# A change to a kernel

A Trainium2 kernel in Tile. Each change is traced through the code before it is run; then its result is given, and at the end why.

## The inputs

From the reference program:

~~~python
D_MODEL = 2048
BATCH = 1
SEQ = 256
DEPTH = 1
D_MLSTM = D_MODEL // 2
N_MLSTM_HEADS = 4
DV_HEAD = D_MLSTM // N_MLSTM_HEADS
DQK_HEAD = DV_HEAD // 2
D_QK = N_MLSTM_HEADS * DQK_HEAD
MLSTM_CHUNK = 128
CONV_WIDTH = 4
D_GMLP = D_MODEL - D_MLSTM
N_GMLP_GROUPS = 8
GMLP_GROUP = D_GMLP // N_GMLP_GROUPS
SPATIAL_CHUNK = 128
D_FF = 5632
N_SUBLAYERS = 3
N_MOD = 3
EPS = 1e-6
D_IN = 2 * D_QK + 2 * D_MLSTM + 2 * N_MLSTM_HEADS + 2 * D_GMLP
SPLITS = tuple(np.cumsum([D_QK, D_QK, D_MLSTM, D_MLSTM, N_MLSTM_HEADS, N_MLSTM_HEADS, D_GMLP])[:].tolist())
kernel_name = "hymba_style_mlstm_gmlp_macaron_adaln"
_first_inputs = setup_inputs
_narrow_inputs = setup_inputs
~~~

The reference program's inputs, by name, type and shape:

~~~text
x: float32 [1, 256, 2048]
c: float32 [1, 2048]
w_ada: float32 [1, 2048, 18432]
b_ada: float32 [1, 18432]
g_pre: float32 [1, 3, 2048]
g_post: float32 [1, 3, 2048]
w_ff_gate: float32 [1, 2, 2048, 5632]
w_ff_up: float32 [1, 2, 2048, 5632]
w_ff_down: float32 [1, 2, 5632, 2048]
w_in: float32 [1, 2048, 5128]
conv_w: float32 [1, 4, 1024]
conv_b: float32 [1, 1024]
b_igate: float32 [1, 4]
b_fgate: float32 [1, 4]
g_mhnorm: float32 [1, 4, 256]
gmlp_ln_g: float32 [1, 1024]
gmlp_ln_b: float32 [1, 1024]
w_spatial: float32 [1, 8, 128, 128]
b_spatial: float32 [1, 8, 128]
w_out: float32 [1, 2048, 2048]
~~~

## The kernel

This version passes the check below.

~~~python
from contextlib import ExitStack
import concourse.bass as bass
import concourse.tile as tile
from concourse import mybir
from concourse.masks import make_identity
from concourse._compat import with_exitstack
F32 = mybir.dt.float32
F32R = mybir.dt.float32r
AF = mybir.ActivationFunctionType
ALU = mybir.AluOpType
AX = mybir.AxisListType
P = 128
D = 2048
S = 256
NT = S // P
NK = D // P
FF = 5632
FB = 512
NBLK = FF // FB
EPS = 1e-6
H = 4
DV = 256
DM = 1024
BIG = 1.0e30
Q0, K0, V0, O0, G0, U0, GV0 = 0, 512, 1024, 2048, 3072, 3080, 4104
@with_exitstack
def tile_layer(
    ctx: ExitStack,
    tc: tile.TileContext,
    x, c, w_ada, b_ada, g_pre, g_post, w_ff_gate, w_ff_up, w_ff_down, w_in,
    conv_w, conv_b, b_igate, b_fgate, g_mhnorm, gmlp_ln_g, gmlp_ln_b,
    w_spatial, b_spatial, w_out, out,
):
    nc = tc.nc
    x, out, c = x[0], out[0], c[0]
    w_ada, b_ada, g_pre, g_post = w_ada[0], b_ada[0], g_pre[0], g_post[0]
    w_ff_gate, w_ff_up, w_ff_down = w_ff_gate[0], w_ff_up[0], w_ff_down[0]
    w_in, w_out, conv_w, conv_b = w_in[0], w_out[0], conv_w[0], conv_b[0]
    b_igate, b_fgate, g_mhnorm = b_igate[0], b_fgate[0], g_mhnorm[0]
    gmlp_ln_g, gmlp_ln_b = gmlp_ln_g[0], gmlp_ln_b[0]
    w_spatial, b_spatial = w_spatial[0], b_spatial[0]
    cpool = ctx.enter_context(tc.tile_pool(name="cpool", bufs=1))
    rawp = ctx.enter_context(tc.tile_pool(name="rawp", bufs=5))
    wsp = ctx.enter_context(tc.tile_pool(name="wsp", bufs=3))
    big = ctx.enter_context(tc.tile_pool(name="big", bufs=1))
    tp = ctx.enter_context(tc.tile_pool(name="tp", bufs=6))
    adap = ctx.enter_context(tc.tile_pool(name="adap", bufs=2))
    sm = ctx.enter_context(tc.tile_pool(name="sm", bufs=2))
    psp = ctx.enter_context(tc.tile_pool(name="psp", bufs=8, space=bass.MemoryType.PSUM))
    uid = [0]
    def nm(s):
        uid[0] += 1
        return f"{s}_{uid[0]}"
    def ps():
        return psp.tile([P, 512], F32, tag="ps", name=nm("ps"))
    def t2(shape=(P, 512), dtype=F32):
        return tp.tile(list(shape), dtype, tag="t2", name=nm("t2"))
    def small(shape, tag):
        return sm.tile(list(shape), F32, tag=tag, name=nm(tag))
    free_slots = list(range(9))
    class Half:
        def __init__(self, t):
            self.t = xt[:, t, :]
        def free(self):
            pass
    class Slot:
        def __init__(self, shape, dtype=F32):
            self.i = free_slots.pop(0)
            self.t = big.tile(list(shape), dtype, tag=f"s{self.i}", name=nm("big"))
        def free(self):
            free_slots.append(self.i)
    ident = cpool.tile([P, P], F32, name="ident")
    make_identity(nc, ident)
    ones = cpool.tile([P, P], F32, name="ones")
    nc.gpsimd.memset(ones, 1.0)
    nhalf = cpool.tile([P, 8], F32, name="nhalf")
    nc.gpsimd.memset(nhalf, -0.5)
    xt = cpool.tile([P, NT, D], F32, name="xt")
    v2r, v1r = t2((64, P)), t2((P, P))
    nc.sync.dma_start(xt[:, 0, :], x[0:P, :])
    nc.sync.dma_start(v2r[0:16], c.rearrange("(k p) -> k p", p=P))
    nc.sync.dma_start(xt[:, 1, :], x[P:2 * P, :])
    nc.sync.dma_start(v2r[16:64], g_pre.rearrange("j (k p) -> (j k) p", p=P))
    nc.sync.dma_start(v1r, b_ada[0:P * P].rearrange("(k p) -> k p", p=P))
    v1 = cpool.tile([P, P], F32, name="v1")
    v2 = cpool.tile([P, 64], F32, name="v2")
    v3 = cpool.tile([P, 48], F32, name="v3")
    cs = cpool.tile([P, NK], F32, name="cs")
    pt = ps()
    nc.tensor.transpose(pt[:, 0:64], v2r, ident[0:64, 0:64])
    nc.scalar.activation(cs, pt[:, 0:16], AF.Silu)
    nc.vector.tensor_copy(v2, pt[:, 0:64])
    pt = ps()
    nc.tensor.transpose(pt[:, 0:P], v1r, ident)
    nc.vector.tensor_copy(v1, pt[:, 0:P])
    hh = cpool.tile([P, NK, S], F32R, name="hh")
    hl = cpool.tile([P, NK, S], F32R, name="hl")
    am = cpool.tile([P, 3, NK], F32, name="am")
    bm = cpool.tile([P, 3, NK], F32, name="bm")
    gg = [None]
    last_split = [None]
    def behind(ins, other):
        if other is not None:
            tc.add_manual_dep(ins.ins, other.ins.name, mybir.DependencyInfo(
                mybir.DependencyClass.NoSync, mybir.DependencyReason.DATA), reason="order")
    def ada_sums(runs, n):
        acc = adap.tile([P, 2, 512], F32, tag="acc", name=nm("acc"))
        nk = 1024 // n
        for k0 in range(0, NK, nk):
            raw = rawp.tile([P, nk, 2, n], F32, tag="raw", name=nm("raw"))
            if runs[1] == runs[0] + n:
                nc.sync.dma_start(
                    raw.rearrange("p k r n -> p k (r n)"),
                    w_ada[k0 * P:(k0 + nk) * P, runs[0]:runs[0] + 2 * n].rearrange("(k p) n -> p k n", p=P))
            else:
                for r in range(2):
                    nc.sync.dma_start(
                        raw[:, :, r, :], w_ada[k0 * P:(k0 + nk) * P, runs[r]:runs[r] + n].rearrange(
                            "(k p) n -> p k n", p=P))
            yield acc
            first = last_split[0]
            for j in range(nk):
                k = k0 + j
                for r in range(2):
                    a = acc[:, r, 0:n]
                    if k == 0:
                        ins = nc.vector.tensor_scalar(a, raw[:, j, r, :], cs[:, 0:1], None, op0=ALU.mult)
                    else:
                        ins = nc.vector.scalar_tensor_tensor(
                            a, raw[:, j, r, :], cs[:, k:k + 1], a, op0=ALU.mult, op1=ALU.add)
                    behind(ins, first)
                    first = None
    def ada_cols(a, r, c0, n):
        sub, kind = r // 3, r % 3
        m0, m = c0 // P, n // P
        pa = ps()
        for i in range(m):
            nc.tensor.transpose(pa[:, i * P:(i + 1) * P], a[:, i * P:(i + 1) * P], ident)
        bias = v1[:, r * NK + m0:r * NK + m0 + m]
        dst = (bm if kind == 0 else am)[:, sub, m0:m0 + m]
        nc.vector.tensor_reduce(out=dst, in_=pa[:, 0:n].rearrange("p (m k) -> p m k", k=P), axis=AX.X, op=ALU.add)
        if kind == 0:
            nc.vector.tensor_tensor(out=dst, in0=dst, in1=bias, op=ALU.add)
        else:
            nc.vector.scalar_tensor_tensor(dst, dst, 1.0, bias, op0=ALU.add, op1=ALU.add)
            gp = v2[:, 16 + sub * NK + m0:16 + sub * NK + m0 + m]
            nc.vector.tensor_tensor(out=dst, in0=dst, in1=gp, op=ALU.mult)
    def ada_row(a, sub, c0):
        if gg[0] is None:
            gg[0] = Slot((P, D))
        br = t2((1, 512))
        nc.sync.dma_start(br, b_ada[(3 * sub + 2) * D + c0:(3 * sub + 2) * D + c0 + 512].unsqueeze(0))
        gpb = t2()
        nc.sync.dma_start(gpb, g_post[sub, c0:c0 + 512].partition_broadcast(P))
        nc.vector.tensor_tensor(out=a[0:1, :], in0=a[0:1, :], in1=br, op=ALU.add)
        yield
        pa = ps()
        nc.tensor.matmul(pa, ones, a, start=True, stop=True)
        nc.vector.scalar_tensor_tensor(
            gg[0].t[:, c0:c0 + 512], pa, 0.5 if sub != 1 else 1.0, gpb, op0=ALU.mult, op1=ALU.mult)
        yield
    def ada_unit(r, half):
        c0 = half * 1024
        for acc in ada_sums((r * D + c0, r * D + c0 + 512), 512):
            yield
        for i in range(2):
            if r % 3 == 2:
                pending.append(ada_row(acc[:, i, :], r // 3, c0 + i * 512))
            else:
                later(ada_cols, acc[:, i, :], r, c0 + i * 512, 512)
    class Side:
        def __init__(self, units, n_main):
            self.gens = [ada_unit(r, half) for r, half in units]
            self.rate = 8.0 * len(units) / max(1, n_main)
            self.credit = 0.0
        def step(self):
            self.credit += self.rate
            while self.credit >= 1.0 and self.gens:
                self.credit -= 1.0
                self._one()
        def _one(self):
            while self.gens:
                try:
                    next(self.gens[0])
                    return
                except StopIteration:
                    self.gens.pop(0)
        def drain(self):
            while self.gens:
                self._one()
            flush()
    side = [None]
    pending = []
    def later(fn, *args):
        def one():
            fn(*args)
            yield
        pending.append(one())
    def pump():
        while pending:
            g = pending.pop(0)
            try:
                next(g)
            except StopIteration:
                continue
            pending.insert(0, g)
            return
    def flush():
        while pending:
            pump()
    FULL = [(0, 4, 0), (4, 4, 4), (8, 4, 8), (12, 4, 12)]
    def load_w(src, k0, nk, c0, w):
        raw = rawp.tile([P, 4, 512], F32, tag="raw", name=nm("raw"))
        nc.sync.dma_start(
            raw[:, 0:nk, 0:w], src[k0 * P:(k0 + nk) * P, c0:c0 + w].rearrange("(k p) n -> p k n", p=P))
        return raw
    def split_w(rawv, slot, w, after):
        if slot is None:
            wh = wsp.tile([P, 2, 512], F32R, tag="wh", name=nm("wh"))
            wl = wsp.tile([P, 2, 512], F32R, tag="wl", name=nm("wl"))
        else:
            wh, wl = slot.t[:, 0], slot.t[:, 1]
        wh, wl = wh[:, :, 0:w], wl[:, :, 0:w]
        nc.scalar.copy(wh, rawv)
        last_split[0] = nc.vector.tensor_tensor(out=wl, in0=rawv, in1=wh.bitcast(F32), op=ALU.subtract)
        behind(last_split[0], after)
        return wh, wl
    def w_tiles(src, segs, c0, slots=(), w=512, after=None):
        i = 0
        for k0, nk, at in segs:
            raw = load_w(src, at, nk, c0, w)
            for half in range(nk // 2):
                wh, wl = split_w(raw[:, 2 * half:2 * half + 2, 0:w], slots[i] if i < len(slots) else None, w,
                                 after if i > 1 else None)
                i += 1
                for j in range(2):
                    yield k0 + half * 2 + j, wh[:, j, :], wl[:, j, :]
                pump()
            if side[0] is not None:
                side[0].step()
    def mm3(o, lh, ll, rh, rl, start, stop):
        nc.tensor.matmul(o, lh, rh, start=start, stop=False, skip_group_check=True)
        nc.tensor.matmul(o, lh, rl, start=False, stop=False, skip_group_check=True)
        nc.tensor.matmul(o, ll, rh, start=False, stop=stop, skip_group_check=True)
    def hold(src, segs, c0, w=512, after=None):
        n = sum(nk for _, nk, _ in segs) // 2
        slots = [None] * min(n, 3) + [Slot((P, 2, 2, 512), F32R) for _ in range(n - 3)]
        return list(w_tiles(src, segs, c0, slots, w, after)), slots[3:]
    def proj_t(src, c0, segs=FULL, banks=None, first=0):
        banks = banks or [ps(), ps()]
        last = segs[-1][0] + segs[-1][1] - 1
        for k, wh, wl in w_tiles(src, segs, c0):
            for m in range(4):
                o = banks[m // 2][:, (m % 2) * S:(m % 2 + 1) * S]
                mm3(o, wh[:, m * P:(m + 1) * P], wl[:, m * P:(m + 1) * P],
                    hh[:, k, :], hl[:, k, :], k == first and m % 2 == 0, k == last)
        return banks
    def tok_mm(k, wh, wl, t, bank):
        mm3(bank, hh[:, k, t * P:(t + 1) * P], hl[:, k, t * P:(t + 1) * P], wh, wl, k == 0, k == NK - 1)
    def proj_tok(src, c0, begun=None, w=512):
        banks, done = begun or ([ps(), ps()], 0)
        for k, wh, wl in w_tiles(src, FULL[done:], c0, w=w):
            for t in range(NT):
                tok_mm(k, wh, wl, t, banks[t][:, 0:w])
        return banks
    def split_act(dh, dl, src):
        nc.scalar.copy(dh, src)
        return nc.vector.tensor_tensor(out=dl, in0=src, in1=dh.bitcast(F32), op=ALU.subtract)
    def rstd_of(parts, n, width):
        ssum = small((P, 1), "ssum")
        if width > 1:
            nc.vector.tensor_reduce(out=ssum, in_=parts, axis=AX.X, op=ALU.add)
            src = ssum
        else:
            src = parts
        me = small((P, 1), "me")
        nc.vector.tensor_scalar(me, src, 1.0 / n, EPS, op0=ALU.mult, op1=ALU.add)
        r = small((P, 1), "rstd")
        nc.gpsimd.tensor_tensor(out=r, in0=me, in1=nhalf[:, 0:1], op=ALU.pow)
        return r
    def sumsq(dst, src):
        junk = t2()
        nc.scalar.activation(junk, src, AF.Square, accum_out=dst)
    def modulate(sub, k0, nk, src, n0, n1, act):
        w = n1 - n0
        hp = t2()[:, 0:nk * w].rearrange("p (k s) -> p k s", s=w)
        for j in range(nk):
            a, b = am[:, sub, k0 + j:k0 + j + 1], bm[:, sub, k0 + j:k0 + j + 1]
            sv = src[:, j * w:(j + 1) * w]
            if act:
                nc.scalar.activation(hp[:, j, :], sv, AF.Identity, bias=b, scale=a)
            else:
                nc.vector.tensor_scalar(hp[:, j, :], sv, a, b, op0=ALU.mult, op1=ALU.add)
        return split_act(hh[:, k0:k0 + nk, n0:n1], hl[:, k0:k0 + nk, n0:n1], hp)
    def x_sumsq(t):
        xp = small((P, 4), "xp")
        for q in range(4):
            sumsq(xp[:, q:q + 1], xt[:, t, q * 512:(q + 1) * 512])
        return rstd_of(xp, D, 4)
    def normed(t, q, r):
        n = t2()
        nc.vector.tensor_scalar(n, xt[:, t, q * 512:(q + 1) * 512], r, None, op0=ALU.mult)
        return n
    def to_h(sub, t, q, n, between=None):
        pn = ps()
        for j in range(4):
            nc.tensor.transpose(pn[:, j * P:(j + 1) * P], n[:, j * P:(j + 1) * P], ident)
        for i in range(0, 4, 2):
            ins = modulate(sub, q * 4 + i, 2, pn[:, i * P:], t * P, (t + 1) * P, q % 2 == 1)
            if between:
                between()
                between = None
        return ins
    def pre_norm_q(sub, q, rs, act=False):
        modulate_q(sub, q, transposed_q(q, rs), act)
    def transposed_q(q, rs):
        ns = [normed(t, q, rs[t]) for t in range(NT)]
        pns = []
        for k2 in range(2):
            pn = ps()
            for j in range(2):
                for t in range(NT):
                    nc.tensor.transpose(
                        pn[:, j * S + t * P:j * S + (t + 1) * P],
                        ns[t][:, (k2 * 2 + j) * P:(k2 * 2 + j + 1) * P], ident)
            pns.append(pn)
        return pns
    def modulate_q(sub, q, pns, act):
        for k2 in range(2):
            modulate(sub, q * 4 + k2 * 2, 2, pns[k2], 0, S, act or k2 == 1)
    def post_norm_t(y, yp, t, z3, last, xin):
        r = rstd_of(yp[t], D, 4)
        xp = small((P, 4), "xp")
        for q in range(4):
            c0 = q * 512
            nc.vector.scalar_tensor_tensor(
                xt[:, t, c0:c0 + 512], z3 if q == 3 else y[t].t[:, c0:c0 + 512], r, xin[t].t[:, c0:c0 + 512],
                op0=ALU.mult, op1=ALU.add)
            if last:
                nc.sync.dma_start(out[t * P:(t + 1) * P, c0:c0 + 512], xt[:, t, c0:c0 + 512])
            else:
                sumsq(xp[:, q:q + 1], xt[:, t, c0:c0 + 512])
        return None if last else rstd_of(xp, D, 4)
    def times_gg(y, t, q, src=None):
        ys = y[t].t[:, q * 512:(q + 1) * 512]
        z = t2() if q == 3 else ys
        nc.vector.tensor_tensor(out=z, in0=ys if src is None else src, in1=gg[0].t[:, q * 512:(q + 1) * 512], op=ALU.mult)
        return z
    def boundary(last_mm, evac, times_g, xin, y, yp, free, nxt, src=None, c0=None, w=512):
        last_mm(0)
        evac(0)
        z0 = times_g(0)
        if nxt is None:
            post_norm_t(y, yp, 0, z0, True, xin)
            last_mm(1)
            evac(1)
            z1 = times_g(1)
            post_norm_t(y, yp, 1, z1, True, xin)
            return None
        r0 = post_norm_t(y, yp, 0, z0, False, xin)
        n0 = [normed(0, q, r0) for q in range(2)]
        last_mm(1)
        for s_ in free:
            s_.free()
        banks = [ps(), ps()]
        evac(1)
        z1 = []
        ins = to_h(nxt, 0, 0, n0[0], lambda: z1.append(times_g(1)))
        kept, slots = hold(src, FULL[:2], c0, w=w, after=ins)
        to_h(nxt, 0, 1, n0[1])
        for k, wh, wl in kept:
            tok_mm(k, wh, wl, 0, banks[0][:, 0:w])
        r1 = post_norm_t(y, yp, 1, z1[0], False, xin)
        n1 = [normed(1, q, r1) for q in range(2)]
        to_h(nxt, 1, 0, n1[0])
        to_h(nxt, 1, 1, n1[1])
        for k, wh, wl in kept[:4]:
            tok_mm(k, wh, wl, 1, banks[1][:, 0:w])
        pre_norm_q(nxt, 2, (r0, r1))
        for k, wh, wl in kept[4:]:
            tok_mm(k, wh, wl, 1, banks[1][:, 0:w])
        pre_norm_q(nxt, 3, (r0, r1))
        for s_ in slots + y + xin + gg:
            s_.free()
        gg[0] = None
        return banks, 2
    def swiglu_evac(g, gb, ub):
        for i in range(2):
            sg, gt = t2(), t2()
            nc.scalar.activation(sg, gb[i], AF.Silu)
            nc.vector.tensor_tensor(out=gt, in0=sg, in1=ub[i], op=ALU.mult)
            split_act(g.t[:, 0, 2 * i:2 * i + 2, :], g.t[:, 1, 2 * i:2 * i + 2, :],
                      gt.rearrange("p (k s) -> p k s", s=S))
            yield
    def swiglu_sum(gb, ub, part):
        pv = part.t.rearrange("p k s -> p (k s)")
        gts = []
        for i in range(2):
            sg, gt = t2(), t2()
            nc.vector.tensor_tensor(out=sg, in0=pv[:, i * 512:(i + 1) * 512], in1=gb[i], op=ALU.add)
            nc.scalar.activation(sg, sg, AF.Silu)
            nc.vector.tensor_tensor(out=gt, in0=pv[:, 1024 + i * 512:1024 + (i + 1) * 512], in1=ub[i], op=ALU.add)
            nc.vector.tensor_tensor(out=gt, in0=sg, in1=gt, op=ALU.mult)
            gts.append(gt)
        part.free()
        g = Slot((P, 2, 4, S), F32R)
        for i in range(2):
            split_act(g.t[:, 0, 2 * i:2 * i + 2, :], g.t[:, 1, 2 * i:2 * i + 2, :],
                      gts[i].rearrange("p (k s) -> p k s", s=S))
        return g
    def swiglu_tok(g, gb, ub):
        gts = []
        for t in range(NT):
            sg, gt = t2(), t2()
            nc.scalar.activation(sg, gb[t], AF.Silu)
            nc.vector.tensor_tensor(out=gt, in0=sg, in1=ub[t], op=ALU.mult)
            gts.append(gt)
        yield
        for i in range(2):
            pg = ps()
            for j in range(2):
                for t in range(NT):
                    m = 2 * i + j
                    nc.tensor.transpose(pg[:, j * S + t * P:j * S + (t + 1) * P], gts[t][:, m * P:(m + 1) * P], ident)
            split_act(g.t[:, 0, 2 * i:2 * i + 2, :], g.t[:, 1, 2 * i:2 * i + 2, :],
                      pg.rearrange("p (k s) -> p k s", s=S))
            yield
    def ffn(idx, supers, begun, xin, nxt, nxt_src=None, nxt_c0=None, nxt_w=512):
        y = None
        yp = [small((P, 4), f"yp{t}") for t in range(NT)]
        def evac_y(si, q, t, bank):
            ys = y[t].t[:, q * 512:(q + 1) * 512]
            if si == 0:
                nc.scalar.copy(ys, bank)
            else:
                nc.vector.tensor_tensor(out=ys, in0=ys, in1=bank, op=ALU.add)
            if si == len(supers) - 1:
                sumsq(yp[t][:, q:q + 1], ys)
        for si, blocks in enumerate(supers):
            gs = []
            n = len(blocks)
            for b, segs, part, banks in blocks:
                if si == 0 and begun is not None and not gs:
                    gb = proj_tok(w_ff_gate[idx], b * FB, begun)
                    ub = proj_tok(w_ff_up[idx], b * FB)
                elif part is not None:
                    gb = proj_t(w_ff_gate[idx], b * FB, segs, None, segs[0][0])
                    ub = proj_t(w_ff_up[idx], b * FB, segs, None, segs[0][0])
                    flush()
                    gs.append(swiglu_sum(gb, ub, part))
                    continue
                else:
                    gb = proj_t(w_ff_gate[idx], b * FB, segs, banks and banks[0])
                    ub = proj_t(w_ff_up[idx], b * FB, segs, banks and banks[1])
                flush()
                gs.append(Slot((P, 2, 4, S), F32R))
                ev = swiglu_tok if si == 0 and begun is not None and len(gs) == 1 else swiglu_evac
                pending.append(ev(gs[-1], gb, ub))
            if y is None:
                y = [Slot((P, D)) for _ in range(NT)] if xin[0].__class__ is Half else [Half(t) for t in range(NT)]
            rows = [(4 * i, 4, 4 * b[0]) for i, b in enumerate(blocks)]
            def mms(k, wh, wl, t):
                g = gs[k // 4].t
                mm3(banks[t], g[:, 0, k % 4, t * P:(t + 1) * P], g[:, 1, k % 4, t * P:(t + 1) * P],
                    wh, wl, k == 0, k == 4 * n - 1)
            for q in range(4):
                banks = [ps(), ps()]
                if si == len(supers) - 1 and q == 2:
                    for s_ in xin:
                        s_.t
                if si == len(supers) - 1 and q == 3:
                    flush()
                    if side[0] is not None:
                        side[0].drain()
                    kept, slots = hold(w_ff_down[idx], rows, q * 512)
                    def last_mm(t):
                        for k, wh, wl in kept:
                            mms(k, wh, wl, t)
                    return boundary(last_mm, lambda t: evac_y(si, q, t, banks[t]), lambda t: times_gg(y, t, q), xin, y, yp, slots + gs,
                                    nxt, nxt_src, nxt_c0, nxt_w)
                else:
                    for k, wh, wl in w_tiles(w_ff_down[idx], rows, q * 512):
                        for t in range(NT):
                            mms(k, wh, wl, t)
                    for t in range(NT):
                        later(evac_y, si, q, t, banks[t])
                        if si == len(supers) - 1:
                            later(times_gg, y, t, q)
            if si < len(supers) - 1:
                for g in gs:
                    g.free()
    gate_up = (w_ff_gate[0], w_ff_up[0])
    rs = [x_sumsq(t) for t in range(NT)]
    def ada_pair(c0, n):
        for acc in ada_sums((D + c0, c0), n):
            yield
        for i in range(2):
            ada_cols(acc[:, i, 0:n], 1 - i, c0, n)
    pns = transposed_q(0, rs)
    for _ in ada_pair(0, 512):
        pass
    modulate_q(0, 0, pns, True)
    def spill(part, u, banks):
        for i in range(2):
            nc.scalar.copy(part.t.rearrange("p k s -> p (k s)")[:, u * 1024 + i * 512:u * 1024 + (i + 1) * 512],
                           banks[i])
            yield
    class First:
        def __init__(self):
            self.credit = 0.0
            self.rate = 0.9
            self.q = 1
            self.gen = ada_pair(512, 512)
        def step(self):
            self.credit += self.rate
            while self.credit >= 1.0 and self.gen:
                self.credit -= 1.0
                self.one()
        def one(self):
            try:
                next(self.gen)
            except StopIteration:
                pre_norm_q(0, self.q, rs, True)
                self.q += 1
                self.gen = ada_pair(self.q * 512, 512) if self.q < 4 else None
                self.one() if self.gen else None
        def until(self, q):
            while self.q <= q:
                self.one()
    first = First()
    side[0] = first
    supers = [[], [], []]
    for bs, n in (((0, 1, 2, 3, 4), 1), ((5, 6, 7), 2)):
        first.until(n - 1)
        for b in bs:
            part = Slot((P, 8, S))
            supers[0 if n == 2 else 1 if b < 4 else 2].append((b, FULL[n:], part, None))
            for u in range(2):
                pending.append(spill(part, u, proj_t(gate_up[u], b * FB, FULL[:n])))
        first.rate = 0.8
    first.until(2)
    banks = [proj_t(gate_up[u], 8 * FB, FULL[:3]) for u in range(2)]
    supers[0].insert(0, (8, FULL[3:], None, banks))
    first.until(3)
    flush()
    supers[2] += [(b, FULL, None, None) for b in (9, 10)]
    side[0] = Side([(r, i) for r in (3, 4, 6, 2) for i in range(2)], 88)
    class Reload:
        def __init__(self, t):
            self.slot = None
            self.t_ = t
        @property
        def t(self):
            if self.slot is None:
                self.slot = Slot((P, D))
                nc.sync.dma_start(self.slot.t, x[self.t_ * P:(self.t_ + 1) * P, :])
            return self.slot.t
        def free(self):
            self.slot.free()
    xin = [Reload(t) for t in range(NT)]
    blocks = [(4718, 410), (4308, 410), (3896, 412), (3484, 412), (G0, 412)]
    begun = ffn(0, supers, None, xin, 1, w_in, *blocks[0])
    side[0] = None
    mix_side = Side([(r, i) for r in (5, 7) for i in range(2)], 46)
    v3r = t2((48, P))
    nc.sync.dma_start(v3r[0:32], conv_w.rearrange("j (k p) -> (j k) p", p=P))
    nc.sync.dma_start(v3r[32:40], conv_b.rearrange("(k p) -> k p", p=P))
    nc.sync.dma_start(v3r[40:48], b_spatial)
    pt = ps()
    nc.tensor.transpose(pt[:, 0:48], v3r, ident[0:48, 0:48])
    nc.vector.tensor_copy(v3, pt[:, 0:48])
    lng = Slot((P, 2, DM))
    nc.sync.dma_start(lng.t[:, 0, :], gmlp_ln_g.partition_broadcast(P))
    nc.sync.dma_start(lng.t[:, 1, :], gmlp_ln_b.partition_broadcast(P))
    wst_s = Slot((P, 8, P))
    wst = wst_s.t
    wspr = Slot((P, 8, P))
    nc.sync.dma_start(wspr.t, w_spatial.rearrange("g t s -> t g s"))
    for i in range(2):
        pw = ps()
        for j in range(4):
            nc.tensor.transpose(pw[:, j * P:(j + 1) * P], wspr.t[:, i * 4 + j, :], ident)
        nc.scalar.copy(wst[:, i * 4:i * 4 + 4, :], pw.rearrange("p (g t) -> p g t", t=P))
    nc.gpsimd.affine_select(out=wst, in_=wst, pattern=[[0, 8], [1, P]], compare_op=ALU.is_ge,
                            fill=0.0, base=0, channel_multiplier=-1)
    wspr.free()
    gbias = cpool.tile([P, 8], F32, name="gbias")
    nc.sync.dma_start(gbias[:, 0:4], b_igate.partition_broadcast(P))
    nc.sync.dma_start(gbias[:, 4:8], b_fgate.partition_broadcast(P))
    gv = Slot((P, NT, DM))
    gu = Slot((P, NT, DM))
    gx = cpool.tile([P, NT, 8], F32, name="gx")
    def part_of(c0, w, lo, n):
        a, b = max(c0, lo), min(c0 + w, lo + n)
        return (a - c0, b - c0, a - lo, b - lo) if a < b else None
    def gated_norm(t):
        st = small((P, 2, 6), "bst")
        for i in range(2):
            nc.vector.bn_stats(out=st[:, i, :], in_=gv.t[:, t, i * 512:(i + 1) * 512])
        mv = small((P, 2), "bmv")
        nc.vector.bn_aggr(out=mv, in_=st)
        ve = small((P, 1), "bve")
        nc.vector.tensor_scalar(ve, mv[:, 1:2], EPS, None, op0=ALU.add)
        r = small((P, 1), "brs")
        nc.gpsimd.tensor_tensor(out=r, in0=ve, in1=nhalf[:, 0:1], op=ALU.pow)
        yield
        for i in range(2):
            gvs = gv.t[:, t, i * 512:(i + 1) * 512]
            nc.vector.tensor_scalar(gvs, gvs, mv[:, 0:1], r, op0=ALU.subtract, op1=ALU.mult)
            nc.vector.tensor_tensor(out=gvs, in0=gvs, in1=lng.t[:, 0, i * 512:(i + 1) * 512], op=ALU.mult)
            nc.vector.tensor_tensor(out=gvs, in0=gvs, in1=lng.t[:, 1, i * 512:(i + 1) * 512], op=ALU.add)
            yield
    for i, (c0, w) in enumerate(blocks):
        banks = proj_tok(w_in, c0, begun if i == 0 else None, w)
        side[0] = mix_side
        for t in range(NT):
            for lo, dst in ((GV0, gv), (U0, gu)):
                pt_ = part_of(c0, w, lo, DM)
                if pt_:
                    nc.scalar.activation(dst.t[:, t, pt_[2]:pt_[3]], banks[t][:, pt_[0]:pt_[1]], AF.Gelu_apprx_tanh)
            pt_ = part_of(c0, w, G0, 8)
            if pt_:
                nc.vector.tensor_tensor(out=gx[:, t, :], in0=banks[t][:, 0:8], in1=gbias, op=ALU.add)
        if i == 2:
            for t in range(NT):
                pending.append(gated_norm(t))
    flush()
    lng.free()
    ea = cpool.tile([P, NT, 4], F32, name="ea")
    lf = cpool.tile([P, NT, 4], F32, name="lf")
    ai = cpool.tile([P, NT, 4], F32, name="ai")
    a0b = cpool.tile([P, 4], F32, name="a0b")
    mprev = cpool.tile([P, 4], F32, name="mprev")
    em = cpool.tile([P, 8], F32, name="em")
    pp_s = Slot((P, 13, P))
    pp = pp_s.t[:, 0:12, :].rearrange("p (h a) l -> p h a l", a=3)
    umask = pp_s.t[:, 12, :]
    nc.gpsimd.affine_select(out=umask, in_=ones, pattern=[[1, P]], compare_op=ALU.is_ge,
                            fill=0.0, base=0, channel_multiplier=-1)
    def gates():
        nc.vector.scalar_tensor_tensor(ea, gx[:, :, 4:8], -1.0, gx[:, :, 4:8], op0=ALU.mult, op1=ALU.max)
        nc.scalar.activation(ea, ea, AF.Exp, scale=-1.0)
        nc.scalar.activation(ea, ea, AF.Ln, bias=1.0)
        nc.vector.tensor_scalar(lf, gx[:, :, 4:8], 0.0, None, op0=ALU.min)
        nc.vector.tensor_tensor(out=lf, in0=lf, in1=ea, op=ALU.subtract)
        yield
        dus = []
        for t in range(NT):
            du = t2()
            nc.vector.tensor_tensor(
                out=du.rearrange("p (h l) -> p h l", l=P), in0=umask.unsqueeze(1).to_broadcast([P, 4, P]),
                in1=lf[:, t, :].unsqueeze(2).to_broadcast([P, 4, P]), op=ALU.mult)
            dus.append(du)
        yield
        pb = ps()
        nc.tensor.matmul(pb[:, 0:8], umask, lf.rearrange("p t h -> p (t h)"), start=True, stop=True)
        nc.vector.tensor_tensor(out=ai, in0=gx[:, :, 0:4], in1=pb[:, 0:8].rearrange("p (t h) -> p t h", h=4),
                                op=ALU.subtract)
        dis = []
        for t in range(NT):
            di = t2()
            nc.vector.tensor_tensor(
                out=di.rearrange("p (h l) -> p h l", l=P), in0=ident.unsqueeze(1).to_broadcast([P, 4, P]),
                in1=ai[:, t, :].unsqueeze(2).to_broadcast([P, 4, P]), op=ALU.mult)
            dis.append(di)
        yield
        for t in range(NT):
            pbr, par = ps(), ps()
            nc.tensor.matmul(pbr, ones, dus[t], start=True, stop=True)
            nc.tensor.matmul(par, ones, dis[t], start=True, stop=True)
            ar, br, mr = t2(), t2(), t2()
            nc.scalar.copy(ar, par)
            nc.scalar.copy(br, pbr)
            yield
            for h in range(H):
                sl = slice(h * P, (h + 1) * P)
                nc.vector.tensor_tensor_scan(mr[:, sl], ar[:, sl], ar[:, sl],
                                             0.0 if t == 0 else mprev[:, h:h + 1], op0=ALU.max, op1=ALU.max)
            br3 = br.rearrange("p (h l) -> p h l", l=P)
            mr3 = mr.rearrange("p (h l) -> p h l", l=P)
            mm_ = t2()
            nc.gpsimd.affine_select(out=mm_.rearrange("p (h l) -> p h l", l=P), in_=mr3,
                                    pattern=[[0, 4], [1, P]], compare_op=ALU.is_ge, fill=BIG,
                                    base=0, channel_multiplier=-1)
            if t == 0:
                nc.vector.tensor_tensor(out=mprev, in0=br3[:, :, P - 1], in1=mr3[:, :, P - 1], op=ALU.add)
                nc.vector.tensor_tensor(out=a0b, in0=ai[:, 0, :], in1=br3[:, :, P - 1], op=ALU.add)
            mt = t2()
            nc.vector.tensor_tensor(out=mt, in0=mr, in1=br, op=ALU.add)
            for h in range(H):
                sl = slice(h * P, (h + 1) * P)
                nc.scalar.activation(pp[:, h, 2 * t, :], mm_[:, sl], AF.Exp, bias=ai[:, t, h:h + 1], scale=-1.0)
                if t == 1:
                    nc.scalar.activation(pp[:, h, 1, :], mr[:, sl], AF.Exp, bias=a0b[:, h:h + 1], scale=-1.0)
            yield
            pe = ps()
            for h in range(H):
                nc.tensor.transpose(pe[:, h * P:(h + 1) * P], mt[:, h * P:(h + 1) * P], ident)
            nc.scalar.activation(em[:, t * 4:t * 4 + 4], pe.rearrange("p (h l) -> p h l", l=P)[:, :, 0], AF.Exp,
                                 scale=-1.0)
            yield
    cat = [None] * 4
    def to_cat(src, base, k2):
        pc = ps()
        for j in range(2):
            k = k2 * 2 + j
            for t in range(NT):
                nc.tensor.transpose(pc[:, j * S + t * P:j * S + (t + 1) * P], src.t[:, t, k * P:(k + 1) * P], ident)
        split_act(cat[base].t[:, k2 * 2:k2 * 2 + 2, :], cat[base + 1].t[:, k2 * 2:k2 * 2 + 2, :],
                  pc.rearrange("p (k s) -> p k s", s=S))
    def spatial():
        for i in range(2):
            for t in range(NT):
                pz = ps()
                for j in range(4):
                    g = i * 4 + j
                    nc.tensor.matmul(pz[:, j * P:(j + 1) * P], wst[:, g, :], gv.t[:, t, g * P:(g + 1) * P],
                                     start=True, stop=True)
                for j in range(4):
                    g = i * 4 + j
                    us = gu.t[:, t, g * P:(g + 1) * P]
                    nc.vector.scalar_tensor_tensor(us, pz[:, j * P:(j + 1) * P], v3[:, 40 + g:41 + g], us,
                                                   op0=ALU.add, op1=ALU.mult)
                yield
        gv.free()
        wst_s.free()
        cat[2], cat[3] = Slot((P, 8, S), F32R), Slot((P, 8, S), F32R)
        for k2 in range(4):
            to_cat(gu, 2, k2)
            yield
        gu.free()
    qk = Slot((P, 8, S))
    def conv(i, banks):
        for m in range(4):
            ch = i * 4 + m
            srcp = banks[m // 2][:, (m % 2) * S:(m % 2 + 1) * S]
            dst = qk.t[:, ch, :]
            nc.vector.tensor_scalar(dst, srcp, v3[:, 24 + ch:25 + ch], v3[:, 32 + ch:33 + ch],
                                    op0=ALU.mult, op1=ALU.add)
            for j in (2, 1, 0):
                sh = 3 - j
                nc.vector.scalar_tensor_tensor(
                    dst[:, sh:S], srcp[:, 0:S - sh], v3[:, j * 8 + ch:j * 8 + ch + 1], dst[:, sh:S],
                    op0=ALU.mult, op1=ALU.add)
            nc.scalar.activation(dst, dst, AF.Silu)
            if m % 2:
                yield
    pending.append(gates())
    pending.append(spatial())
    for i in range(2):
        banks = proj_t(w_in, i * 512)
        pending.insert(0, conv(i, banks))
    vv = Slot((P, NT, DM))
    def v_half(i):
        banks = proj_tok(w_in, V0 + i * 512)
        for t in range(NT):
            nc.scalar.copy(vv.t[:, t, i * 512:(i + 1) * 512], banks[t])
    v_half(0)
    flush()
    sps = []
    def scores():
        for h in range(H):
            pS = ps()
            nc.tensor.matmul(pS[:, 0:S], qk.t[:, 4 + h, 0:P], qk.t[:, h, :], start=True, stop=True)
            nc.tensor.matmul(pS[:, S:S + P], qk.t[:, 4 + h, P:S], qk.t[:, h, P:S], start=True, stop=True)
            sp = t2((P, 384))
            nc.vector.scalar_tensor_tensor(
                sp, pS[:, 0:384], float(P) ** -0.5, pp[:, h, :, :].rearrange("p a l -> p (a l)"),
                op0=ALU.mult, op1=ALU.mult)
            sps.append(sp)
            yield
    pending.append(scores())
    v_half(1)
    flush()
    qk.free()
    pp_s.free()
    so = Slot((P, NT, DM))
    gmb = Slot((P, DM))
    nc.sync.dma_start(gmb.t, g_mhnorm.rearrange("h e -> (h e)").partition_broadcast(P))
    num = Slot((P, NT, DM))
    nsq = cpool.tile([P, NT, 4], F32, name="nsq")
    rec = cpool.tile([P, 8], F32, name="rec")
    qv = cpool.tile([P, 8], F32, name="qv")
    fac = cpool.tile([P, 8], F32, name="fac")
    def values():
        pd = ps()
        for h in range(H):
            sp = sps[h]
            hs = slice(h * DV, (h + 1) * DV)
            pn = ps()
            nc.tensor.matmul(pn[:, 0:DV], sp[:, 0:P], vv.t[:, 0, hs], start=True, stop=True)
            nc.tensor.matmul(pn[:, DV:2 * DV], sp[:, P:2 * P], vv.t[:, 0, hs], start=True, stop=False)
            nc.tensor.matmul(pn[:, DV:2 * DV], sp[:, 2 * P:3 * P], vv.t[:, 1, hs], start=False, stop=True)
            nc.tensor.matmul(pd[:, h:h + 1], sp[:, 0:P], ones[:, 0:1], start=True, stop=True)
            nc.tensor.matmul(pd[:, 4 + h:5 + h], sp[:, P:2 * P], ones[:, 0:1], start=True, stop=False)
            nc.tensor.matmul(pd[:, 4 + h:5 + h], sp[:, 2 * P:3 * P], ones[:, 0:1], start=False, stop=True)
            for t in range(NT):
                nc.scalar.copy(num.t[:, t, hs], pn[:, t * DV:(t + 1) * DV])
                junk = t2((P, DV))
                nc.scalar.activation(junk, num.t[:, t, hs], AF.Square, accum_out=nsq[:, t, h:h + 1])
            yield
        nc.vector.tensor_copy(rec, pd[:, 0:8])
        nc.vector.scalar_tensor_tensor(rec, rec, -1.0, rec, op0=ALU.mult, op1=ALU.max)
        nc.vector.tensor_tensor(out=rec, in0=rec, in1=em, op=ALU.max)
        nc.vector.reciprocal(out=rec, in_=rec)
        nc.vector.tensor_tensor(out=qv, in0=nsq.rearrange("p t h -> p (t h)"), in1=rec, op=ALU.mult)
        nc.vector.tensor_tensor(out=qv, in0=qv, in1=rec, op=ALU.mult)
        nc.vector.tensor_scalar(qv, qv, 1.0 / DV, EPS, op0=ALU.mult, op1=ALU.add)
        nc.gpsimd.tensor_tensor(out=qv, in0=qv, in1=nhalf, op=ALU.pow)
        nc.vector.tensor_tensor(out=fac, in0=qv, in1=rec, op=ALU.mult)
        yield
    pending.append(values())
    for i in range(2):
        banks = proj_tok(w_in, O0 + i * 512)
        for t in range(NT):
            ss = so.t[:, t, i * 512:(i + 1) * 512]
            nc.scalar.activation(ss, banks[t], AF.Sigmoid)
            nc.vector.tensor_tensor(out=ss, in0=ss, in1=gmb.t[:, i * 512:(i + 1) * 512], op=ALU.mult)
    flush()
    vv.free()
    gmb.free()
    cat[0], cat[1] = Slot((P, 8, S), F32R), Slot((P, 8, S), F32R)
    def heads():
        for h in range(H):
            hs = slice(h * DV, (h + 1) * DV)
            for t in range(NT):
                nc.vector.scalar_tensor_tensor(so.t[:, t, hs], num.t[:, t, hs], fac[:, t * 4 + h:t * 4 + h + 1],
                                               so.t[:, t, hs], op0=ALU.mult, op1=ALU.mult)
            if h:
                to_cat(so, 0, h - 1)
                yield
        to_cat(so, 0, H - 1)
        yield
    yp = [small((P, 4), f"yp{t}") for t in range(NT)]
    y = None
    def wo_mm(k, wh, wl, t, bank):
        ch, cl = cat[2 * (k // 8)].t, cat[2 * (k // 8) + 1].t
        mm3(bank, ch[:, k % 8, t * P:(t + 1) * P], cl[:, k % 8, t * P:(t + 1) * P], wh, wl, k == 8, k == 7)
    def wo_half(q, half, banks):
        for k, wh, wl in w_tiles(w_out, FULL[2:] if half == 0 else FULL[:2], q * 512):
            for t in range(NT):
                wo_mm(k, wh, wl, t, banks[t])
    def wo_evac(q, t, bank):
        sumsq(yp[t][:, q:q + 1], bank)
    pending.append(heads())
    b0 = [ps(), ps()]
    wo_half(0, 0, b0)
    flush()
    num.free()
    so.free()
    y = [Slot((P, D)) for _ in range(NT)]
    for q in range(4):
        banks = b0 if q == 0 else [ps(), ps()]
        if q:
            wo_half(q, 0, banks)
        if q < 3:
            wo_half(q, 1, banks)
            for t in range(NT):
                later(wo_evac, q, t, banks[t])
                later(times_gg, y, t, q, banks[t])
        else:
            flush()
            side[0].drain()
            kept, slots = hold(w_out, FULL[:2], q * 512)
            def last_mm(t):
                for k, wh, wl in kept:
                    wo_mm(k, wh, wl, t, banks[t])
            side[0] = None
            begun = boundary(last_mm, lambda t: wo_evac(q, t, banks[t]),
                             lambda t: times_gg(y, t, q, banks[t]), [Half(t) for t in range(NT)], y, yp, slots + cat,
                             2, w_ff_gate[1], 0)
    side[0] = Side([(8, i) for i in range(2)], 100)
    whole = [(b, FULL, None, None) for b in range(NBLK)]
    ffn(1, [whole[0:4], whole[4:8], whole[8:11]], begun, [Half(t) for t in range(NT)], None)
_INS = ["x", "c", "w_ada", "b_ada", "g_pre", "g_post", "w_ff_gate", "w_ff_up", "w_ff_down", "w_in",
        "conv_w", "conv_b", "b_igate", "b_fgate", "g_mhnorm", "gmlp_ln_g", "gmlp_ln_b",
        "w_spatial", "b_spatial", "w_out"]
_OUTS = [((1, 256, 2048), "float32")]
def kernel(**inputs):
    import numpy as _np
    import concourse.bacc as _bacc
    import concourse.tile as _tile
    from concourse import mybir as _mybir
    from concourse.bass_utils import run_bass_kernel_spmd as _run
    nc = _bacc.Bacc("TRN2", target_bir_lowering=False, num_devices=1)
    arrays, args = {}, []
    for name in _INS:
        a = _np.ascontiguousarray(inputs[name])
        arrays[f"in_{name}_dram"] = a
        args.append(nc.dram_tensor(f"in_{name}_dram", a.shape, _mybir.dt.from_np(a.dtype), kind="ExternalInput").ap())
    for i, (shape, dtype) in enumerate(_OUTS):
        dt = _mybir.dt.from_np(_np.dtype(dtype))
        args.append(nc.dram_tensor(f"out_{i}_dram", shape, dt, kind="ExternalOutput").ap())
    with _tile.TileContext(nc) as tc:
        tile_layer(tc, *args)
    r = _run(nc, [arrays], core_ids=[0])
    return r.results[0]["out_0_dram"]
~~~

## The check

Each version is built for the chip and then run in the instruction-level simulator with its race detector on. The run must end, and the outputs must be finite and agree with the reference within bounds. A version can fail by a data race, a semaphore race, a deadlock, NaN or inf, wrong values, a read of memory that it has not written, or a refusal by the build. The simulator fills memory that was never written with NaN and refuses most reads of bytes that still belong to an earlier tile. Tile gives a tile its slot at its first write; tiles of one tag take their slots in the order in which the code first writes them, while other ready work may be reordered; a deadlock over slots is found when the kernel is built. The race detector takes semaphore waits and drains, with what follows from them, as order. Queue order serves between TensorE's matmuls and transposes, except in the row-tile case below; on another engine it does not order a compute instruction's write after an earlier compute instruction's read, whatever the distance. It also counts as data races, when nothing orders them, two engines on one PSUM bank and 32-partition quadrant, reads included; two matmuls from different row tiles of one tiling mode into one bank and quadrant; and two Pool instructions in which different Q7 cores both read or both write the same 16 partitions, the cores being counted from each operand's start partition. A wait on an engine's compute instruction covers its earlier compute instructions. Most reads of SBUF or PSUM bytes last written under another tensor's name are refused, padding included.

## Change 1, to the kernel above

~~~diff
--- before.py
+++ after.py
@@ -544,7 +544,7 @@
     first.until(3)
     flush()
     supers[2] += [(b, FULL, None, None) for b in (9, 10)]
-    side[0] = Side([(r, i) for r in (3, 4, 6, 2) for i in range(2)], 88)
+    side[0] = Side([(r, i) for r in (3, 4, 6, 7, 2) for i in range(2)], 104)
     class Reload:
         def __init__(self, t):
             self.slot = None
@@ -561,7 +561,7 @@
     blocks = [(4718, 410), (4308, 410), (3896, 412), (3484, 412), (G0, 412)]
     begun = ffn(0, supers, None, xin, 1, w_in, *blocks[0])
     side[0] = None
-    mix_side = Side([(r, i) for r in (5, 7) for i in range(2)], 46)
+    mix_side = Side([(5, 0), (5, 1)], 40)
     v3r = t2((48, P))
     nc.sync.dma_start(v3r[0:32], conv_w.rearrange("j (k p) -> (j k) p", p=P))
     nc.sync.dma_start(v3r[32:40], conv_b.rearrange("(k p) -> k p", p=P))
~~~

### Trace

1. Hunk 1: the side work of `ffn(0, ...)` goes from 8 units at 64/88 to 10 units at 80/104, with r = 7 ahead of r = 2. It touches `acc`, `raw`, `am[:,2,:]`, `v1[:,112:128]`, and the time at which the `gg` slot is taken and filled. Hunk 2: `mix_side` keeps only r = 5, at 16/40. It touches `gg` for sub 1, and the slot list during the mixer.

2. Operands of the moved unit: r = 7 gives `sub, kind = 2, 1`, so `dst` is `am[:, 2, m0:m0+m]`. The bias columns are 7·16 + m0, at most 127, inside `v1` of 128 columns, copied whole at the start. `gp` reads `v2` columns up to 63, also written. The sub 2 modulation is read only at the boundary after the mixer. This closes.

3. Calls per unit: `ada_sums` with n = 512 has `nk = 2`, so it yields 8 times. The `_one` call after the eighth yield resumes the unit, queues its rows in `pending`, and in the same call starts the next unit. Unit u (from 0) therefore finishes at call 8u + 9. With the new list, (2,0) is unit 8 and finishes at call 73; (2,1) is unit 9 and finishes at call 81.

4. Steps in ffn(0): `w_tiles` calls `side[0].step()` once per segment.
   - Super 0: block 8 has one segment twice (2), blocks 5, 6, 7 have two segments twice (12), and down has 4 rows for 4 q (16): 30.
   - Super 1: blocks 0 to 3 have three segments twice (24), plus 16 down: total 70.
   - Super 2: block 4 has 6, blocks 9 and 10 have 8 each: total 92. Down has 3 segments per q: 95 after q = 0, 98 after q = 1, 101 after q = 2.

   The constant 104 includes the 3 segments of q = 3, which come after the drain.

5. Before the change: the rate is 0.7273 and (2,1) is unit 7, finishing at call 65, reached at step 90. Its rows were queued before any `times_gg` of the last super.

6. After the change, first half: the rate is 0.7692. Step 95 gives 73.08 credits, so call 73 falls in the last segment of q = 0. `pending.append(ada_row(...))` for c0 = 0 and 512 precedes the `later(times_gg, y, t, q)` of q = 0, which follows the `w_tiles` loop. Columns 0 to 1023 of `gg` are thus written before q = 0 and q = 1 read them. That half closes, by one step.

7. Second half: step 101 gives 77.69 credits, so 77 calls. Calls 73 to 77 make only five yields of (2,1); call 81 is not reached. Does the drain rescue it? At q = 3 the code is `flush()` and only then `side[0].drain()`. After the q = 2 loop, `later(times_gg, y, t, q)` was queued for both t, and this `flush()` issues them at the latest. They read `gg[0].t[:, 1024:1536]` as `in1`. The rows for c0 = 1024 and 1536 are appended only inside `drain()`, hence later in program order.

8. Who wrote those bytes? `gg[0] = Slot((P, D))` is a fresh tile, first written by the c0 = 0 row; only the rows of (2,0) have written it, columns 0 to 1023. Columns 1024 to 1535 hold whatever earlier tile used that big slot, under another name. Tile's tracking cannot move a later write ahead of an earlier read; it makes the write wait on that read. The read is reached on every schedule. q = 3 would be safe, since `times_gg(0)` in `boundary` follows the drain.

9. Slots at that point: three `gs`, one `gg`, two `Reload`, and three from `hold` of six pairs make 9 of 9. `Half` takes none. No empty pop arises.

10. Mixer: at 0.4, (5,0) finishes at call 9, step 23, and (5,1) at call 17, step 43. Steps number 16 for the four remaining blocks, 8 for q and k, 8 for v, 8 for o: 40. `wo_half(0, 0, b0)` reaches 42, and step 43 is inside `wo_half(0, 1, banks)`, before the q = 0 `times_gg` calls are queued. All rows precede their readers. The later `gg` slot does not raise the eventual peak, as it was previously held from an earlier point.

11. Ranking: the one fault is the multiply for q = 2 in ffn(0), reading a quarter of `gg` before its row is written. It precedes any output, and the stale bytes belong to another tile, so the refusal of such a read is expected ahead of wrong values or NaN. Forecast: the check should stop on a read of memory unwritten under that tile's name.

Verdict before the run: it reads memory that it has not written, or goes out of bounds (chance of passing: 4 in 100).

### Result

The version read memory that it had not written, or went out of bounds.

~~~text
RuntimeError: Attempt to read data for sbuf tensor big_967_7730 (id: 854) accessed memory that's potentially conflicting with
  - big_89_642 (line 69, id: 88)
~~~

## Trying a fix

Steps 7 and 8 found it: `big_967_7730` (id 854) is likely the `gg` tile read by the q = 2 `times_gg`, and `big_89_642` (line 69, id 88) the earlier big-slot tile owning those bytes. The repair must bring call 81 to step 101 or earlier.

~~~diff
--- before.py
+++ after.py
@@ -545,5 +545,5 @@
     flush()
     supers[2] += [(b, FULL, None, None) for b in (9, 10)]
-    side[0] = Side([(r, i) for r in (3, 4, 6, 7, 2) for i in range(2)], 104)
+    side[0] = Side([(r, i) for r in (3, 4, 6, 7, 2) for i in range(2)], 96)
     class Reload:
         def __init__(self, t):
~~~

At 80/96 the rate is 0.8333: call 73 falls at step 88 and call 81 at step 98, so the rows for columns 1024 to 2047 are queued ahead of the q = 2 multiplies. The `gg` slot is taken during block 10, later than before the change, and the slot count stays at 9 of 9. The residual risk is an unforeseen wait over `acc`, `raw` or `t2`; the mixer, where call 17 precedes the readers by one step, is the tightest remaining place. Chance of passing: 90 in 100.

The patched version passed the check.

The run bears out that finishing unit (2,1) by step 98 cures the fault: the missing writes now precede their reader. It also shows the new mixer schedule passing, though not alone, and the patched version was not run on a chip. "The repair must bring call 81 to step 101 or earlier" is too strong, since draining ahead of the q = 2 multiplies would also serve. The mixer is not "the tightest remaining place" either: call 17, at step 43, queues the rows for columns 1024 to 2047, whose first readers are the q = 2 multiplies, queued only after step 52. The tightest place is the repaired one, where call 81 falls at step 98 and its readers are queued after step 101. The patch gives up part of the spread to 104; all ten units stay.

## Why change 1 failed

The deciding rule: Tile orders conflicting accesses in the order traced, and a flush placed ahead of `drain()` issues readers whose rows that drain has yet to queue. The passing kernel has the same order at q = 3. What protected it was the count: (2,1) finished at call 65, step 90, before the last super's down projection. A chip would likely multiply by block 3's spilled sums and give wrong output (not run).

The trace in hindsight. Step 7 decided it, and the failing run agrees. Recounted: 8u + 9 gives 73 and 81; steps total 30, 70, 92, 95, 98, 101; 95 · 80/104 = 73.08; the mixer reaches call 9 at step 23 and call 17 at step 43. Step 8 left the earlier tile as "whatever earlier tile used that big slot"; the slot list makes it the part of block 3: that part took slot 3, and the next tile to take slot 3 is `gg`. Counting the `nm` calls gives that part the name `big_89`, as in the message, so the tile read is `gg`. The first run stopped before the mixer of step 10; the patched version keeps that schedule and passed.

To carry over. When credit-paced side work is reordered or its rate changed, compute the step at which each producing unit finishes and compare it with the point where its first reader is queued, or issued if it does not pass through the same queue; a drain placed after the flush that issues the reader comes too late.
